# A change to a kernel

A Trainium2 kernel in raw Bass. Each change is traced through the code before it is run; then its result is given, and at the end why.

## The inputs

From the reference program:

~~~python
D_MODEL = 1024
BATCH = 1
SEQ = 512
DEPTH = 2
MEM_LEN = 256
D_FF = 2816
CONV_CH = 256
CONV_W = 31
SC_CH = 256
SC_W = 3
N_HEADS = 8
HEAD_DIM = 64
ATT_W = N_HEADS * HEAD_DIM
IDX_HEADS = 4
IDX_DIM = 64
TOPK_MAX = 256
Q_BLOCK = 128
ROPE_THETA = 10000.0
XA_HEADS = 4
XA_DIM = D_MODEL // XA_HEADS
MIX_W = CONV_CH + SC_CH + ATT_W
SPLIT_SIZES = (CONV_CH, CONV_CH,
               SC_CH, SC_CH, SC_CH,
               ATT_W, ATT_W, ATT_W,
               IDX_HEADS * IDX_DIM, IDX_DIM, IDX_HEADS)
N_IN = sum(SPLIT_SIZES)
SPLIT_POINTS = tuple(int(v) for v in np.cumsum(SPLIT_SIZES)[:-1])
IDX_SCALE = (IDX_HEADS ** -0.5) * (IDX_DIM ** -0.5)
RET_HEADS = 4
RET_QK_DIM = 64
RET_V_DIM = 128
RET_CHUNK = 128
DIFF_HEADS = 4
DIFF_HEAD_DIM = 64
DIFF_V_DIM = 2 * DIFF_HEAD_DIM
FFN_HIDDEN = ((int(math.ceil(8 * D_MODEL / 3)) + 255) // 256) * 256
NORM_EPS = 1e-6
RET_Q_W = RET_HEADS * RET_QK_DIM
RET_V_W = RET_HEADS * RET_V_DIM
DIFF_V_W = DIFF_HEADS * DIFF_V_DIM
def setup_inputs(seed=0):
    out = dict(first_inputs(seed))
    for name, value in second_inputs(seed + 1).items():
        if name != "x":
            out[name + "_2"] = value
    return out
def setup_inputs(seed=0):
    import zlib
    import numpy as np
    out = dict(_drawn_inputs(seed))
    spreads = {}
    factors = {'ffn1_norm': 3.291,
     'conf_ln_g': 4.903,
     'conf_ln_b': 4.841,
     'xa_norm': 8.0,
     'mem_norm': 8.0,
     'ffn2_norm': 5.337,
     'final_norm': 3.314,
     'ret_norm_2': 17.005,
     'diff_norm_2': 12.894,
     'ffn_norm_2': 2.979,
     'final_norm_2': 8.119}
    for name, (base, spread) in spreads.items():
        noise = np.random.default_rng([zlib.crc32(name.encode()), seed]).standard_normal(out[name].shape)
        drawn = base * np.exp(spread * noise) if base else spread * noise
        out[name] = __import__('jax').numpy.asarray(drawn.astype(out[name].dtype))
    for name, factor in factors.items():
        out[name] = (out[name] * factor).astype(out[name].dtype)
    return out
~~~

## The kernel

This version passes the check below. Parts that the changes do not touch are left out, as marked.

~~~python
import math
from contextlib import ExitStack, contextmanager, nullcontext
import numpy as np
import concourse.bass as bass
from concourse import mybir
F32 = mybir.dt.float32
F32R = mybir.dt.float32r
I32 = mybir.dt.int32
ACT = mybir.ActivationFunctionType
ALU = mybir.AluOpType
AX_X = mybir.AxisListType.X
P = 128
S = 512
D = 1024
F = 2816
KT = D // P
NQ = S // P
# ... lines 18 to 36 left out
C_ID, C_ONE, C_ROT, C_DIST, C_NEG, C_DEC, C_BIG, C_INV = 0, 128, 256, 384, 896, 1408, 1920, 2048
# ... lines 38 to 101 left out
def constants():
# ... lines 103 to 109 left out
    c[:, C_DIST:C_DIST + S] = dist
    c[:, C_NEG:C_NEG + S] = np.where(dist >= 0, 0.0, -BIG)
    c[:, C_DEC:C_DEC + S] = np.where(m - p >= 0, m - p, 1e9)
    c[:, C_BIG:C_BIG + P] = np.where(np.arange(P)[None, :] <= p, 0.0, BIG)
    inv = (10000.0 ** (-np.arange(0, 64, 2) / 64)).astype(np.float32)
    c[:, C_INV] = inv[np.arange(P) % 32] * np.where(np.arange(P) % 64 < 32, 1.0, -1.0)
    c[:, C_ONE:C_ONE + P] = 1.0
    return c
class At:
    def __init__(self, base, i=0):
        self.base, self.i = base, i
        self.slot, self.no, self.turn = base % RING, base + 4 * i, base // RING + i
    def plus(self, c):
        return At(self.base + c, self.i)
def swapped(n, c):
    return c if (n - c % 2) % RING < 3 else c ^ 1
class Chain:
    def __init__(self, sem):
        self.sem, self.base, self.k = sem, 0, 0
    def done(self, eng, ins):
        ins.then_inc(self.sem, 1)
        self.k += 1
        eng.wait_ge(self.sem, self.base + self.k)
    @contextmanager
    def loop(self, eng, start, end, per):
        base, k = self.base, self.k
        with eng.Fori(start, end) as i:
            self.base = base + (i - start) * per
            yield i
            assert self.k == k + per, f"per should be {self.k - k}"
        self.base, self.k = base, k + per * (end - start)
def two_blocks(nc, A, out):
    ctx = ExitStack()
    with ctx:
        def sb(name, shape, dt=F32):
            return ctx.enter_context(nc.sbuf_tensor(name, shape, dt))
        def sem(name):
            return ctx.enter_context(nc.semaphore(name))
# ... lines 148 to 153 stand in the diff
        rstd = sb("rstd", [P, S])
        small = sb("small", [P, 128])
# ... lines 156 to 161 stand in the diff
        sums = sb("sums", [P, 8 * HC])
        with ExitStack() as operands:
            u_hi, u_lo, h_hi, h_lo = (
                operands.enter_context(nc.sbuf_tensor(n, [P, KT * S], F32R)) for n in ("u_hi", "u_lo", "h_hi", "h_lo"))
        spare = sb("spare", [P, 4 * KT * S])
        U_HI, U_LO, H_HI = 0, KT, 2 * KT
        bank = [ctx.enter_context(nc.psum_tensor(f"bank{i}", [P, S], F32)) for i in range(8)]
        def from_slot(n):
            return [bank[(n + i) % RING] for i in range(RING)] + bank[RING:]
        def two_slots(w, p, k):
            slots = slice(p.slot, p.slot + 2) if p.slot < 3 else slice(0, RING, 3)
            return w[:, slots, k * P:(k + 1) * P]
        def block_at(p, t, banks=None):
            o = banks[t // 2] if banks else bank[(p.slot + t // 2) % RING]
            return o[:, t % 2 * 2 * P:t % 2 * 2 * P + 2 * P]
        def view(at, n):
            return mem[:, at:at + n]
        def tile(t, k, n=1):
            if isinstance(k, int):
                return t[:, k * S:(k + n) * S]
            return t[:, bass.ds(k * S, n * S)]
        def col(k):
            return par[:, k:k + 1] if isinstance(k, int) else par[:, bass.ds(k, 1)]
        def f32(ap):
            return ap.bitcast(F32)
        ident = const[:, C_ID:C_ID + P]
# ... lines 188 to 194 stand in the diff
        conv = [view(15108, S), view(15620, S)]
        gate_t, tanh_t, up_t = view(0, S), view(S, S), view(2 * S, S)
        kept, part_2, part_3 = view(3 * S, S), view(4 * S, HS), view(4 * S + HS, HS)
        w_sum = view(10752, 4 * HC)
        u_half = sums.rearrange("p (k s n) -> p k s n", s=2, n=HS)
        t_sum = [u_half[:, 0:4, 0, :], u_half[:, 0:4, 1, :], u_half[:, 4:8, 1, :], u_half[:, 4:8, 0, :]]
        t_sign = [1.0, 1.0, -1.0, 1.0]
        pair_s = [[tile(spare, U_HI + 2 * b + i) for i in range(2)] for b in range(4)]
        early_s = [[spare[:, S * k + at:S * k + at + P * (i + 1)] for k, at in to]
                   for i, to in enumerate((((H_HI, 0), (H_HI, P)), ((H_HI + 1, 0), (H_HI + 1, 2 * P)), ((3 * KT, 0), (3 * KT + 1, 0))))]
        def pair_of(i):
            return early_s[i] if i < 3 else pair_s[i % 4]
        px = [tile(spare, U_HI + 4 + i)[:, 0:MEM] for i in range(4)]
        q_t, k_t, v_t = view(0, 2048), view(2048, 2048), view(4096, 2048)
        work = [view(6144 + WTILES[t], P * (t + 1)) for t in range(NQ)]
        pt = [[view(7424 + 1664 * i, 2048) for i in range(2)],
              [spare[:, U_LO * S + 1664 * i:U_LO * S + 1664 * i + 2048] for i in range(2)]]
        q_idx = [view(7424 + S * h, S) for h in range(2)]
        halves = q_idx
        idx_halves = [view(2048 + S * i, S) for i in range(C_AV)]
        a_pad = [view(9472 + (PAD + S) * i, PAD + S) for i in range(2)]
        k_idx = view(10556, S)
        tap_t = [tile(spare, H_HI + 6 + i) for i in (0, 1, KT, KT + 1)]
        rot_c, rot_s, rstd_2 = (tile(spare, H_HI + i) for i in (4, 5, KT + 4))
        relu_t = [view(8448 + S * i, S) for i in range(2)]
        c_pad = [view(11520 + (SC_PAD + S) * i, SC_PAD + S) for i in range(2)]
        b_gate = [view(12548 + S * i, S) for i in range(2)]
        yb_t = [view(10752, S), b_gate[0]]
        sc_t = tap_t[0]
        qx = view(0, 4096)
        km, vm = view(4096, 2048), view(6144, 2048)
        mem_in = view(8192, 2048)
        ptx = [view(10240 + 1024 * i, 1024) for i in range(2)]
        dq_t, dk_t, dv_t = view(0, 1024), view(1024, 1024), view(2048, 2048)
        rq_t, rk_t, rv_t = view(4096, 1024), view(5120, 1024), view(6144, 2048)
        d_pt = [view(8192 + P * (t * (t + 1) // 2), P * (t + 1)) for t in range(NQ)]
        d_s = [[view(9472 + P * (t * (t + 1) + j * (t + 1)), P * (t + 1)) for j in range(2)] for t in range(NQ)]
# ... lines 232 to 246 left out
        j_diag, j_scale = y_buf[0], conv[1]
# ... lines 248 to 250 left out
        var, inv = small[:, 24:28], small[:, 28:32]
# ... lines 252 to 261 left out
        j_var, j_inv = ln_var, ln_inv
# ... lines 263 to 280 left out
        stat_mm, stat_var, stat_inv, stat_diag, stat_bc, rstd_set = (
            sem(n) for n in ("stat_mm", "stat_var", "stat_inv", "stat_diag", "stat_bc", "rstd_set"))
# ... lines 283 to 315 left out
        block = ctx.enter_context(nc.Block())
        @block.sync
        def _(sp_e):
            def load(p, w, l, k0, kn, c, width=P):
                sp_e.wait_ge(split, p.no + 1)
                dst = raw[:, p.slot, 0:kn * P].rearrange("p (k n) -> p k n", n=P)[:, :, 0:width]
                cols = slice(c, c + width) if isinstance(c, int) else bass.ds(c, width)
# ... lines 323 to 337 left out
            def load_plain(n, l, name, chunks, first=0, values=False):
                with sp_e.Fori(0, chunks // 4) as i:
                    for j in range(4):
                        load(At(n + j, i), W[name], l, 0, KT, (i * 4 + (first + (swapped(n + j, j) if values else j))) * P)
            sp_e.dma_start(const[:, 0:2 * P], A["consts"][:, 0:2 * P]).then_inc(first_in, 16)
# ... lines 343 to 367 left out
            sp_e.dma_start(const[:, 2 * P:C_N], A["consts"][:, 2 * P:C_N]).then_inc(setup_in, 16)
            for l in range(2):
# ... lines 370 to 383 left out
                load_plain(n + O_KV + 8, l, "xa_wkv", 8, first=8, values=True)
# ... lines 385 to 394 left out
                sp_e.dma_start(out[0, t * P:(t + 1) * P, :], y_out[:, t * D:(t + 1) * D]).then_inc(stored, 16)
            sp_e.wait_ge(stored, 16 * NQ)
        @block.tensor
        def _(pe):
            mm = nc.tensor.matmul
            def chunk(p, rhs_hi, rhs_lo, kn=KT, last=None, n=S, ks=None, order=None, to=None, after=None):
                order = order or range(kn)
                ks = ks or order
                if ks[0] == order[0]:
                    pe.wait_ge(split, p.no + RING + 1)
                    if after is None:
                        pe.wait_ge(taken, p.no + 1)
                    elif after is not FREE:
                        pe.wait_ge(taken, after + RING + 1)
                s = p.slot
                for k in ks:
                    if last is not None and k >= kn - 2:
                        pe.wait_ge(last[0], last[1] - (kn - 1 - k))
                    w = slice(k * P, (k + 1) * P)
                    r = slice(k * n, (k + 1) * n)
                    o = (to or bank[s])[:, 0:n]
                    mm(o, w_hi[:, s, w], rhs_hi[:, r], start=k == order[0], stop=False)
                    mm(o, w_hi[:, s, w], rhs_lo[:, r], start=False, stop=False)
                    ins = mm(o, w_lo[:, s, w], rhs_hi[:, r], start=False, stop=k == order[-1])
                if ks[-1] == order[-1]:
                    ins.then_inc(tiles, 1)
            def stat(q):
                pe.wait_ge(sq_sum, 8 * q - (q == 12))
                if q == 12:
                    pe.wait_ge(last_squared, 1)
                for t in range(NQ):
                    ins = mm(bank[7][:, t:t + 1], sumsq[:, t * P:(t + 1) * P], one, start=True, stop=q < 12)
                    if q == 12:
                        ins = mm(bank[7][:, t:t + 1], last_square[:, t * P:(t + 1) * P], one, start=False, stop=True)
                if q == 8:
                    for t in range(NQ):
                        ins = mm(bank[7][:, NQ + t:NQ + t + 1], j_sum[:, t * P:(t + 1) * P], one, start=True, stop=True)
# ... lines 432 to 438 stand in the diff
                    pe.wait_ge(u_ready, 8 * q + 6)
                chunk(p, u_hi, u_lo, last=last if j == 0 else None)
                if j == 0 and q and q != 8:
                    stat(q)
                if j == 1 and q and q != 8:
                    spread(q)
            def product(o, w, rhs):
                for k in range(KT // 2):
                    (wh, wl), (rh, rl) = w(k), rhs(k)
                    mm(o, wh, rh, start=k == 0, stop=False)
                    mm(o, wh, rl, start=False, stop=False)
                    ins = mm(o, wl, rh, start=False, stop=k == KT // 2 - 1)
                return ins
            def fast_pair(p, m, fast):
                p1 = p.plus(1)
                m1, m5 = bank[p.slot][:, 0:HS], bank[p.slot][:, HS:S]
                m2, m3 = bank[p1.slot][:, 0:HS], bank[p1.slot][:, HS:S]
                m6, m7, m4 = (bank[RING + i][:, 0:HS] for i in range(3))
                def plain_w(slot, half):
                    return lambda k: tuple(w[:, slot, half * HC + k * P:half * HC + (k + 1) * P] for w in (w_hi, w_lo))
                def summed_w(j):
                    return lambda k: tuple(w[:, j * HC + k * P:j * HC + (k + 1) * P] for w in (sum_hi, sum_lo))
                def plain_u(half, tokens):
                    return lambda k: tuple(u[:, (4 * half + k) * S + tokens * HS:(4 * half + k) * S + (tokens + 1) * HS]
                                           for u in (u_hi, u_lo))
                def summed_u(j):
                    return lambda k: (t_hi[:, j, k, :], t_lo[:, j, k, :])
                pe.wait_ge(split, p.no + RING + 1)
                pe.wait_ge(taken, p1.no + 1)
                product(m1, plain_w(p.slot, 0), plain_u(0, 0))
                product(m2, plain_w(p.slot, 1), plain_u(1, 0)).then_inc(tiles, 1)
                pe.wait_ge(t_split, T_COUNT * (fast + 1))
                pe.wait_ge(s_split, m + 2)
                product(m5, summed_w(S1), summed_u(T1)).then_inc(w_mm, 1)
                product(m6, summed_w(S2), summed_u(T2)).then_inc(w_mm, 1)
                product(m3, summed_w(S4), plain_u(1, 1)).then_inc(w_mm, 1)
                product(m7, summed_w(S3), summed_u(T3)).then_inc(w_mm, 1)
                pe.wait_ge(split, p1.no + RING + 1)
                product(m4, plain_w(p1.slot, 1), summed_u(T4)).then_inc(tiles, 1)
            def result_transpose(k):
# ... lines 479 to 481 left out
                for t in range(NQ):
                    ins = nc.tensor.transpose(bank[4 + k % 2][:, t * P:(t + 1) * P], z_in[:, k * S + t * P:k * S + (t + 1) * P], ident)
                ins.then_inc(x_tr, 1)
            def ffn(n, q, f, end=False):
                for g, (f0, fn) in enumerate(F_GROUPS):
                    if g == 0:
# ... lines 488 to 491 left out
                        for j in range(0 if q else 1, 4):
# ... lines 493 to 495 left out
                            if not q and j == 1:
                                pe.wait_ge(x_set, KT)
                                pe.wait_ge(par_in_set, 16 * 15)
                                for t in range(3):
                                    ins = nc.tensor.transpose(bank[6][:, t * P:(t + 1) * P], par_in[:, t * P:(t + 1) * P], ident)
# ... lines 501 to 532 left out
            def transposes(e, src, blocks, to, width=P):
                for j in range(blocks):
                    ins = nc.tensor.transpose(bank[to][:, j * P:(j + 1) * P], src[:, j * P:(j + 1) * P], ident)
                ins.then_inc(e, 1)
            def values(p, hi, lo, blocks, outs, last, n=S, after=None):
# ... lines 538 to 543 left out
                for t, o in zip(blocks, outs):
                    for k in range(KT):
                        u = slice(k * n + t * P, k * n + (t + 1) * P)
                        mm(o, hi[:, u], two_slots(w_hi, p, k), start=k == 0, stop=False)
                        mm(o, hi[:, u], two_slots(w_lo, p, k), start=False, stop=False)
                        ins = mm(o, lo[:, u], two_slots(w_hi, p, k), start=False, stop=k == KT - 1)
# ... lines 550 to 553 left out
            def values_half(n, c, hi, lo, to=None, after=None):
                p, blocks = At(n - c % 2), (2, 3) if c % 2 else (0, 1)
                values(p, hi, lo, blocks, [block_at(p, t, to) for t in blocks], NQ - 1, after=after)
            pe.wait_ge(first_in, 32)
            nc.tensor.transpose(bank[3][:, 0:2 * KT], par_in[0:2 * KT, 0:P], const[0:2 * KT, C_ID:C_ID + 2 * KT]).then_inc(par_tr, 1)
            for t in range(NQ):
                pe.wait_ge(x_landed[t], 16)
                for k in range(KT - 1):
                    if t == 0 and X_BANK[k] == 3:
                        pe.wait_ge(par_set, 1)
                    ins = nc.tensor.transpose(bank[X_BANK[k]][:, t * P:(t + 1) * P], x_in[:, t * D + k * P:t * D + (k + 1) * P], ident)
# ... lines 565 to 568 left out
            for t in range(NQ):
                k = KT - 1
                ins = nc.tensor.transpose(bank[X_BANK[k]][:, t * P:(t + 1) * P], x_in[:, t * D + k * P:t * D + (k + 1) * P], ident)
            ins.then_inc(x_tr, 1)
            for l in range(2):
# ... lines 574 to 577 left out
                for c in range(C_V2):
# ... lines 579 to 585 left out
                    if p == 1:
                        pe.wait_ge(taken, n0 + RING + 1)
                        for t in range(NQ):
                            ins = nc.tensor.transpose(bank[7][:, 4 * t:4 * t + 4], y_buf[0][64:68, t * P:(t + 1) * P],
                                                      const[64:68, C_ID + 64:C_ID + 68])
# ... lines 591 to 594 left out
                    if 3 <= p < 6:
                        for i in range(4 * p - 12, 4 * p - 8):
                            t, h = 1 + i // 4, i % 4
                            rows = slice(64 * (h % 2), 64 * (h % 2) + 64)
                            if i >= 4:
                                pe.wait_ge(idx_relu, 12 * l + i - 3)
                            mm(bank[I_BANK[i % 4]][:, 0:P * (t + 1)], q_idx[h // 2][rows, t * P:(t + 1) * P],
                               k_idx[rows, 0:P * (t + 1)], start=True, stop=True).then_inc(idx_mm, 1)
                s0, t0 = SCORES1 * l, TRANS1 * l
                def pv_pair(c):
# ... lines 605 to 609 left out
                    for j in range(NQ):
                        for e in range(2):
                            at = j * S + 64 * (2 * c + e)
                            ins = mm(turned[2][64 * e:64 * e + 64, j * P:S], v_t[:, at:at + 64],
# ... lines 614 to 617 left out
                for i in range(16 + LAG + 2):
                    if i < 16:
# ... lines 620 to 626 left out
                        for e in range(2):
                            rows = slice(64 * e, 64 * e + 64)
                            ins = mm(turned[D_BANK[i % 2][e]][:, 0:P * (t + 1)], q_t[rows, c * S + t * P:c * S + (t + 1) * P],
# ... lines 630 to 641 left out
                    for t in LATE_BLOCKS.get(i, ()):
                        values(At(n0 + C_V2), u_hi, u_lo, (t,), [block_at(At(n0 + C_V2), t)], NQ - 1)
                    if n >= 5 and n % 4 == 1:
                        pv_pair(n // 4 - 1)
                    if i == 6:
                        pe.wait_ge(taken, n0 + N_IN1 + RING)
                        pe.wait_ge(tap_added, ADDED * (l + 1))
                        mm(turned[3][:, :], ones, conv[0], start=True, stop=False)
                        mm(turned[3][:, :], ones, conv[1], start=False, stop=True).then_inc(ln_mean, 1)
                    if i == 9:
                        pe.wait_ge(ln_sq, 2 * l + 2)
                        for t in range(NQ):
                            for c in range(2):
                                ins = mm(turned[3][:, t:t + 1], y_buf[c][:, t * P:(t + 1) * P], one, start=c == 0, stop=c == 1)
                        ins.then_inc(ln_mm, 1)
                    if i == 12:
                        pe.wait_ge(ln_d, l + 1)
                        mm(turned[3][:, :], ones, rope_t, start=True, stop=True).then_inc(ln_bc, 1)
# ... lines 660 to 682 left out
                for c in range(8):
# ... lines 684 to 687 left out
                    if 2 <= c < 6:
# ... lines 689 to 692 left out
                        for k in range(2):
                            for t in range(2):
                                ins = nc.tensor.transpose(bank[S_BANK[r % 2]][:, (2 * k + t) * P:(2 * k + t + 1) * P],
                                                          mem_in[:, t * D + (2 * r + k) * P:t * D + (2 * r + k + 1) * P], ident)
# ... lines 697 to 700 left out
                for g in range(4):
                    p = At(n0 + 2 * g)
                    values(p, h_hi, h_lo, (0, 1), [bank[p.slot][:, 0:MEM], bank[p.slot][:, MEM:2 * MEM]], 1, n=MEM)
                s0, t0 = SCORES1 * l + 16, TRANS1 * l + 32
                pe.wait_ge(taken, n0 + RING)
                for i in range(16 + LAG + 2):
                    if i < 16:
# ... lines 708 to 713 left out
                        for c in range(2):
                            ins = mm(turned[S_BANK[i % 3]][:, 0:MEM], qx[:, (2 * h + c) * S + t * P:(2 * h + c) * S + (t + 1) * P],
# ... lines 716 to 723 left out
                    if n >= 5 and n % 4 == 1:
                        h = n // 4 - 1
                        pe.wait_ge(t_set, t0 + 4 * h + 4)
                        for d in range(2):
                            if 2 * h + d >= 3:
                                pe.wait_ge(o_ready, PV1 * l + 4 + 2 * h + d - 2)
                            for j in range(2):
                                ins = mm(turned[(2 * h + d + 1) % 3][:, :], vm[:, j * D + (2 * h + d) * P:j * D + (2 * h + d + 1) * P],
# ... lines 732 to 735 left out
            for l in range(2):
# ... lines 737 to 750 left out
                def d_scores(i):
# ... lines 752 to 757 left out
                    for j in range(2):
                        rows = slice(64 * j, 64 * j + 64)
                        ins = mm(bank[4 + j][:, 0:P * (t + 1)], dq_t[rows, at + t * P:at + (t + 1) * P],
# ... lines 761 to 771 left out
                def d_values(i):
# ... lines 773 to 781 left out
                    for j in range(t + 1):
                        ins = mm(bank[7][:, t * P:(t + 1) * P], d_pt[t][:, j * P:(j + 1) * P],
# ... lines 784 to 789 left out
                def r_scores(r):
# ... lines 791 to 797 left out
                    for x_ in range(2):
                        rows = slice(64 * x_, 64 * x_ + 64)
                        ins = mm(r_bank[x_][:, 0:S - j * P], rk_t[rows, e * S + j * P:e * S + (j + 1) * P],
                                 rq_t[rows, e * S + j * P:(e + 1) * S], start=True, stop=True)
                    ins.then_inc(r_mm, 1)
                def r_values(h):
# ... lines 804 to 807 left out
                    for t in range(NQ):
                        for j in range(t + 1):
                            ins = mm(r_bank[x_][:, t * P:(t + 1) * P], sd[x_][j][:, (t - j) * P:(t - j + 1) * P],
# ... lines 811 to 818 left out
                for c in range(24):
# ... lines 820 to 833 left out
                    if l == 0 and c == 4:
                        pe.wait_ge(j_diag_set, 1)
                        pe.wait_ge(rstd_set, q + 1)
                        mm(bank[7][:, :], ones, j_diag, start=True, stop=True).then_inc(j_bc, 1)
# ... lines 838 to 879 left out
        def _(act):
# ... lines 881 to 889 left out
            def keep_rstd(q):
                act.wait_ge(stat_bc, q + 1)
# ... lines 892 to 1028 left out
            for l in range(2):
# ... lines 1030 to 1036 left out
                for c in range(C_V2 + 1):
# ... lines 1038 to 1049 left out
                    if 0 <= p < C_AV:
                        act.wait_ge(idx_sined, C_AV * l + p + 1)
                        for h in range(4 if p else 2):
                            at, to = 32 * h, 32 * (h ^ 1)
                            act.dma_start(idx_halves[p][to:to + 32, :], y_buf[p % 2][at:at + 32, :]).then_inc(idx_changed[p], 16)
                    if C_Q <= p < C_V:
# ... lines 1056 to 1060 left out
                        for h in range(4):
                            at, to = 32 * h, 32 * (h ^ 1)
                            act.dma_start(halves[p % 2][to:to + 32, :], y_buf[p % 2][at:at + 32, :]).then_inc(changed[p % 2], 16)
                    if c in (C_AG, C_AG + 1):
                        act.wait_ge(taken, n0 + c + RING + 1)
                        a(y_buf[c % 2], y_buf[c % 2], ACT.Tanh, scale=0.5).then_inc(a_tanh, 1)
# ... lines 1067 to 1081 left out
                    if C_V <= c < C_V2:
                        values_stored(2 * l, n0 + c, c - C_V, v_t, inv)
# ... lines 1084 to 1090 left out
                for i in range(16 + LAG + 3):
# ... lines 1092 to 1104 left out
                    if i in (15, 16):
# ... lines 1106 to 1110 left out
                        a(y_buf[c], conv[c], ACT.Tanh, scale=0.5).then_inc(ln_t, 1)
# ... lines 1112 to 1120 left out
                    if i in (2, 4):
                        c = C_V2 + i // 2 - 1
                        values_stored(2 * l, n0 + c, c - C_V, v_t, inv, more=False)
# ... lines 1124 to 1188 left out
            for l in range(2):
# ... lines 1190 to 1193 left out
                token_scale = inv if l else j_inv
                def decays(e):
                    if e:
                        act.wait_ge(r_dec, 8 * l + 4)
                    for x_ in range(2):
                        a(decay_t[x_], const[:, C_DEC:C_DEC + S], ACT.Exp, scale=LOG_GAMMA[2 * e + x_]).then_inc(dec_set, 1)
# ... lines 1200 to 1227 left out
                for c in range(24):
# ... lines 1229 to 1236 left out
                    if c == 2:
                        act.wait_ge(stat_diag, q + 1)
# ... lines 1239 to 1273 left out
                        r_round(0)
                    if c in VALUES2 and c % 2:
                        step(At(L + c - 1))
                        step(At(L + c))
                r_round(1)
                for h in (2, 3):
                    r_copy(h)
                for h in (2, 3):
                    r_round(h)
                plain_finish(L + O2_OUT, 9 + 2 * l, G_FFNN2 + 8 * l)
                ffn(L + O2_FFN, 9 + 2 * l, 4 + l, G_ATTN2 + 8 * (l + 1), more=l == 0)
            act.wait_ge(stat_inv, 13)
            act.wait_ge(x_set, 24)
            for t in range(2):
                yt = y_out[:, t * D:(t + 1) * D]
                a(yt, yt, ACT.Copy, scale=inv[:, t:t + 1]).then_inc(y_scaled[t], 1)
        @block.vector
        def _(v):
            tt, ts, stt = nc.vector.tensor_tensor, nc.vector.tensor_scalar, nc.vector.scalar_tensor_tensor
            chain = Chain(chain_v)
            def rest_of_weights(p, ahead=RING):
                v.wait_ge(rounded, p.no + ahead + 1)
                tt(w_lo[:, p.slot, :], raw[:, p.slot, :], f32(w_hi[:, p.slot, :]), ALU.subtract).then_inc(split, 1)
            def rest(dst_hi, dst_lo, src, scale, e):
                stt(dst_lo, src, scale, f32(dst_hi), ALU.mult, ALU.subtract).then_inc(e, 1)
            def scaled(dst, p, factor=1.0, src=None):
                v.wait_ge(tiles, p.no + 1)
                stt(dst, (src or bank[p.slot])[:, :], factor, rstd[:, :], ALU.mult, ALU.mult).then_inc(taken, 1)
            def values_taken(v0, n, c, dst, scales, to=None, more=True):
                p, at = At(n - 1), 3 * S + c // 2 * 2 * P
                v.wait_ge(tiles, p.no + 2)
                v.wait_ge(v_set, v0 + c // 2 * 3 + 3)
                ts(dst[:, at:at + 2 * P], block_at(p, 3, to), scales[:, 3:4], None, ALU.mult).then_inc(taken, 2)
                if more:
                    rest_of_weights(p)
                    rest_of_weights(p.plus(1))
            def make_diag(values, to, e):
# ... lines 1311 to 1316 stand in the diff
                if q == 8:
                    chain.done(v, ins)
                    chain.done(v, nc.vector.reciprocal(j_var, var))
                    chain.done(v, stt(j_var, bank[7][:, NQ:2 * NQ], 1.0 / D, j_var, ALU.mult, ALU.mult))
                    ins = ts(j_var, j_var, EPS, None, ALU.add)
                ins.then_inc(stat_var, 1)
# ... lines 1323 to 1329 stand in the diff
                v.wait_ge(u_rounded, k + 8 * q + 1)
                rest(tile(u_hi, k), tile(u_lo, k), tile(x, k), col(gain), u_ready)
            def rest_of_sums(m):
                v.wait_ge(s_rounded, m + 1)
                tt(sum_lo[:, :], w_sum, f32(sum_hi[:, :]), ALU.subtract).then_inc(s_split, 1)
            def summed(q, j):
                t0 = T_COUNT * FAST[q]
                b11, b12, b22, b21 = t_sum
                if j == T1:
                    v.wait_ge(t_src, KT * (FAST[q] + 1))
                    ins = tt(b11, b11, b12, ALU.subtract)
                elif j == T3:
                    v.wait_ge(t_made, t0 + 1)
                    ins = tt(b12, b22, b12, ALU.subtract)
                elif j == T2:
                    ins = tt(b22, b22, b11, ALU.add)
                else:
                    v.wait_ge(t_made, t0 + 3)
                    ins = tt(b21, b22, b21, ALU.subtract)
                ins.then_inc(t_made, 1)
            def rest_of_summed(q, j):
                v.wait_ge(t_rounded, T_COUNT * FAST[q] + j + 1)
                stt(t_lo[:, j], t_sum[j], t_sign[j], f32(t_hi[:, j]), ALU.mult, ALU.subtract).then_inc(t_split, 1)
            def residual(p, k, factor):
                v.wait_ge(tiles, p.no + 1)
                stt(tile(x, k), bank[p.slot][:, :], factor, tile(x, k), ALU.mult, ALU.add).then_inc(taken, 1)
            def result(k):
                v.wait_ge(x_tr, 8 + k + 1)
                nc.vector.tensor_copy(y_out.rearrange("p (t d) -> p t d", t=NQ)[:, :, k * P:(k + 1) * P],
                                      bank[4 + k % 2][:, :].rearrange("p (t n) -> p t n", n=P)).then_inc(x_set, 1)
            def ffn(n, q, f, gain, factor, more=True):
                for g, (f0, fn) in enumerate(F_GROUPS):
                    fast = quick(q, g)
                    def gate(p, f_at):
                        if f_at is not None:
                            v.wait_ge(f_ready, F_TILES * f + (f_at - 1) + 1)
                        v.wait_ge(tiles, p.no + 1)
                        tt(gate_t, bank[p.slot][:, :], rstd[:, :], ALU.mult).then_inc(taken, 1)
                    def up(p, f_at, h_at):
# ... lines 1369 to 1371 left out
                        chain.done(v, stt(gate_t, tanh_t, 1.0, gate_t, ALU.add, ALU.mult))
# ... lines 1373 to 1385 left out
                    def fast_up(p, m, f_at, h_at):
                        v.wait_ge(w_mm, m * 4 + 8)
                        chain.done(v, tt(part_3, bank[RING + 1][:, 0:HS], part_2, ALU.add))
                        stt(up_t[:, HS:S], part_3, -1.0, kept[:, HS:S], ALU.mult, ALU.subtract)
                        v.wait_ge(tiles, p.no + 1)
                        chain.done(v, stt(up_t[:, 0:HS], part_3, -1.0, bank[RING + 2][:, 0:HS], ALU.mult, ALU.subtract))
                        tt(up_t, up_t, rstd[:, :], ALU.mult).then_inc(taken, 1)
                        v.wait_ge(f_tanh, F_TILES * f + f_at + 1)
                        chain.done(v, stt(gate_t, tanh_t, 1.0, gate_t, ALU.add, ALU.mult))
# ... lines 1395 to 1443 left out
                        for k in range(5, KT):
                            result(k)
                        continue
                    after = q + 1 if end else q + g
                    with out_turns(v, after if end or not after else None) as turn:
                        for i in (turn if (end or not after) and after in FAST else [turn]):
                            for j in range(4):
                                if not (q or g):
                                    v.wait_ge(t_src, i * 4 + j + 1)
                                residual(At(n + j, i), i * 4 + j, factor)
                                rest_of_weights(At(n + j, i))
                                if not (q or g):
                                    k = i * 4 + j
                                    if k in (3, 4, 5, 6):
                                        rest_of_summed(q, T_ORDER[k - 3])
                                    if k in (2, 3, 4, 5):
                                        summed(q, T_ORDER[k - 2])
                                if end:
                                    finish(q + 1, i * 4 + j, i * 4 + (gain + j))
                    n = n + 8
            def plain_finish(n, q, gain):
                with out_turns(v, q) as turn:
                    for i in (turn if q in FAST else [turn]):
                        for j in range(4):
                            residual(At(n + j, i), i * 4 + j, 1.0)
                            rest_of_weights(At(n + j, i))
                            finish(q, i * 4 + j, i * 4 + (gain + j))
            def normalise(i, p, s_at):
                v.wait_ge(p_exp, s_at + 1)
                chain.done(v, nc.vector.reciprocal(row_inv[i % 4], row_sum[i % 4]))
                ts(p, p, row_inv[i % 4], None, ALU.mult).then_inc(p_norm, 1)
            v.sem_inc(split, RING)
            v.sem_inc(taken, RING)
            v.sem_inc(s_made, 2)
            v.sem_inc(s_split, 1)
            v.sem_inc(w_mm, 4)
            v.wait_ge(par_tr, 1)
# ... lines 1481 to 1486 stand in the diff
            for j in (1, 2):
                rest_of_weights(At(j), 0)
            v.wait_ge(x_squared, NQ)
# ... lines 1490 to 1496 stand in the diff
                chain.done(v, tt(pr, pr, lam_in[:, (2 * i + 1) * P:(2 * i + 2) * P], ALU.mult))
                ins = nc.vector.tensor_reduce(lam_s[:, 2 * i:2 * i + 2], pr.rearrange("p (l d) -> p l d", l=2), AX_X, ALU.add)
                if i == 0:
                    chain.done(v, ins)
            ins.then_inc(par_set, 1)
            chain.done(v, nc.vector.tensor_copy(ang, pos_i))
            chain.done(v, ts(ang, ang, const[:, C_INV:C_INV + 1], None, ALU.mult))
            chain.done(v, ts(turns, ang, 1.0 / (2 * math.pi), ROUND, ALU.mult, ALU.add))
            chain.done(v, ts(turns, turns, ROUND, None, ALU.subtract))
            chain.done(v, stt(ang, turns, -TWO_PI[0], ang, ALU.mult, ALU.add))
            chain.done(v, stt(ang, turns, -TWO_PI[1], ang, ALU.mult, ALU.add))
            stt(cos_t[:, :], turns, -TWO_PI[2], ang, ALU.mult, ALU.add).then_inc(tab_set, 1)
            def tables():
                v.wait_ge(lam_exp, 1)
                chain.done(v, tt(neg_lam, lam_s[:, 2:4], lam_s[:, 0:2], ALU.subtract))
                for l in range(2):
                    chain.done(v, ts(neg_lam[:, l:l + 1], neg_lam[:, l:l + 1], -LAM_INIT[l], None, ALU.add))
                v.wait_ge(par_tr, 2)
                chain.done(v, nc.vector.tensor_copy(par[:, 2 * KT:G_N], bank[6][:, 2 * KT:G_N]))
                ts(par[:, G_DW:G_DWB], par[:, G_DW:G_DWB], 0.5, None, ALU.mult)
                for l in range(2):
                    ts(par[:, G_DIF + l:G_DIF + l + 1], par[:, G_DIF + l:G_DIF + l + 1], 1.0 - LAM_INIT[l], None, ALU.mult)
                tt(par[:, G_JOINT:G_JOINT + KT], par[:, G_FINAL:G_FINAL + KT], par[:, G_ATTN2:G_ATTN2 + KT], ALU.mult)\
                    .then_inc(par_set, 1)
                v.wait_ge(tab_sin, 1)
                chain.done(v, stt(cos_t[:, :], sin_t[:, :], -2.0, sin_t[:, :], ALU.mult, ALU.mult))
                chain.done(v, ts(cos_t[:, :], cos_t[:, :], 1.0, None, ALU.add))
                stt(sin_t[:, :], sin_t[:, :], 2.0, cos_half, ALU.mult, ALU.mult).then_inc(tab_set, 1)
                v.wait_ge(par_set, 3)
            for l in range(2):
                L = L1_AT[l]
                turned = from_slot(L + O_OUT)
                ffn(L, 4 * l, 2 * l, G_MIX + 8 * l, 0.25)
                n0, q, r0 = L + O_MIX, 4 * l + 1, ROPES * l
                def rotary(p, dst, factor=1.0, rows=P):
                    at = At(n0 + p)
                    v.wait_ge(tiles, at.no + 1)
                    tt(y_buf[p % 2][0:rows, :], bank[at.slot][0:rows, :], rot_s[0:rows, :], ALU.mult).then_inc(idx_sined, 1)
                    if rows < P:
                        tt(y_buf[0][64:68, :], bank[at.slot][64:68, :], rstd[64:68, :], ALU.mult)
                    stt(dst[0:rows, :], bank[at.slot][0:rows, :], factor, rot_c[0:rows, :], ALU.mult, ALU.mult).then_inc(taken, 1)
# ... lines 1538 to 1541 left out
                def sine_and_cosine(p, factor=1.0):
                    at = At(n0 + p)
                    v.wait_ge(tiles, at.no + 1)
                    tt(y_buf[p % 2], bank[at.slot][:, :], rot_s, ALU.mult).then_inc(sined, 1)
                    stt(bank[at.slot][:, :], bank[at.slot][:, :], factor, rot_c, ALU.mult, ALU.mult).then_inc(cosined, 1)
                def combine_halves(p, dst, factor):
                    v.wait_ge(changed[p % 2], 64 * (4 * l + (p - C_Q) // 2 + 1))
                    v.wait_ge(cosined, 8 * l + p - C_Q + 1)
                    stt(dst, halves[p % 2], factor, bank[At(n0 + p).slot][:, :], ALU.mult, ALU.add).then_inc(taken, 1)
# ... lines 1551 to 1560 left out
                def take(c):
# ... lines 1562 to 1570 left out
                    elif c < C_BG:
                        scaled(y_buf[c % 2], at)
# ... lines 1573 to 1591 left out
                for c in range(C_V2):
# ... lines 1593 to 1602 left out
                    if c == 2:
                        combine(0, k_idx, rows=64)
                        v.wait_ge(wi_tr, l + 1)
                        ts(w_idx, bank[7][:, 0:16], 1.0 / 16, None, ALU.mult).then_inc(wi_set, 1)
# ... lines 1607 to 1613 left out
                    elif (c - C_V) % 2:
                        top_rounds(rounds_before(c - 1), rounds_before(c))
                        values_taken(10 * l, n0 + c, c - C_V, v_t, inv, more=False)
# ... lines 1617 to 1621 left out
                    if 3 <= p < 6:
                        for i in range(4 * p - 12, 4 * p - 8):
# ... lines 1624 to 1628 left out
                            base = work[t] if h else const[:, C_NEG + S - n:C_NEG + S]
                            stt(work[t], relu_t[i % 2][:, 0:n], w_idx[:, 4 * t + h:4 * t + h + 1], base, ALU.mult, ALU.add)\
                                .then_inc(idx_add, 1)
                        v.wait_ge(idx_add, 12 * l + 4 * p - 8)
                    if p in (C_AG, C_AG + 1):
# ... lines 1634 to 1636 left out
                        stt(ap, y_buf[p % 2], 1.0, ap, ALU.add, ALU.mult).then_inc(a_glu, 1)
# ... lines 1638 to 1645 left out
                for i in range(16 + LAG + 4):
                    if i == 3:
                        reciprocals(2).then_inc(r_inv, 1)
                    if i < 16:
# ... lines 1650 to 1656 left out
                        mask = work[t] if t else const[:, C_BIG:C_BIG + P]
# ... lines 1658 to 1662 left out
                    if 1 <= i < 17:
# ... lines 1664 to 1666 left out
                        elif i > EARLY:
                            chain.done(v, reciprocals(i - 1))
                            for e in range(2):
                                p_ = pair_of(i - 1)[e][:, 0:n]
                                ins = ts(p_, p_, row_inv[2 * b + e], None, ALU.mult)
# ... lines 1672 to 1674 left out
                    if i == 5:
                        values_taken(10 * l, n0 + C_V2 + 1, 3, v_t, inv, more=False)
# ... lines 1677 to 1687 left out
                    if i == 7:
                        v.wait_ge(ln_mean, l + 1)
                        for c in range(2):
                            stt(conv[c], turned[3][:, :], -1.0 / 256, conv[c], ALU.mult, ALU.add).then_inc(ln_cent, 1)
                    if i == 10:
                        v.wait_ge(ln_mm, l + 1)
                        ts(ln_var, turned[3][:, 0:NQ], 1.0 / 256, LN_EPS, ALU.mult, ALU.add).then_inc(ln_v, 1)
                    if i == 11:
                        v.wait_ge(ln_i, l + 1)
                        make_diag(ln_inv, rope_t, ln_d)
# ... lines 1698 to 1701 left out
                    if i in (16, 17):
                        c = i - 16
                        v.wait_ge(ln_t, 2 * l + c + 1)
                        stt(conv[c], y_buf[c], 1.0, conv[c], ALU.add, ALU.mult).then_inc(a_glu, 1)
# ... lines 1706 to 1711 left out
                for c in range(8):
# ... lines 1713 to 1720 left out
                    if c == 1:
                        v.wait_ge(mem_i, l + 1)
                        for t in range(2):
                            mt = mem_in[:, t * D:(t + 1) * D]
                            ins = ts(mt, mt, mem_inv[:, t:t + 1], None, ALU.mult)
                        ins.then_inc(mem_n, 1)
                    if 3 <= c < 7:
                        r = c - 3
                        for k in range(2 * r, 2 * r + 2):
                            v.wait_ge(gm_rounded, 8 * l + 2 * r + 2)
                            ks = slice(k * MEM, (k + 1) * MEM)
# ... lines 1732 to 1765 left out
            for l in range(2):
# ... lines 1767 to 1770 left out
                token_scale = inv if l else j_inv
# ... lines 1772 to 1784 left out
                def d_reduce(i):
                    h, t = divmod(i, NQ)
                    n = P * (t + 1)
                    if t == 0:
                        chain.done(v, stt(bias_t, const[:, C_DIST:C_DIST + S], SLOPE[h], const[:, C_NEG:C_NEG + S],
                                          ALU.mult, ALU.subtract))
# ... lines 1791 to 1797 left out
                def d_normalise(i):
# ... lines 1799 to 1803 left out
                    chain.done(v, ts(r1_, r1_, neg_lam[:, l:l + 1], None, ALU.mult))
                    chain.done(v, ts(p1, p1, r1_, None, ALU.mult))
                    stt(p0, p0, r0_, p1, ALU.mult, ALU.add).then_inc(p_norm, 1)
# ... lines 1807 to 1816 left out
                def variance(sums, e):
                    ts(sums, sums, 1.0 / P, EPS, ALU.mult, ALU.add).then_inc(e, 1)
                def gate(h):
                    v.wait_ge(g_tanh, 4 * l + h + 1)
                    chain.done(v, stt(gate_s[h], tanh_g[h % 2], 1.0, gate_s[h], ALU.add, ALU.mult))
                def gated(h):
                    v.wait_ge(r_out, 4 * l + h + 1)
                    stt(z_t[h], z_t[h], 0.5, gate_s[h], ALU.mult, ALU.mult).then_inc(r_gated, 1)
# ... lines 1825 to 1827 left out
                for c in range(24):
# ... lines 1829 to 1852 left out
                    if l == 0 and 4 <= c < 12:
# ... lines 1854 to 1856 left out
                        stt(tile(x, k), tile(x, k), col(G_FINAL + k), j_scale, ALU.mult, ALU.mult).then_inc(x_set, 1)
# ... lines 1858 to 1886 left out
            ts(var, bank[7][:, 0:NQ], 1.0 / D, EPS, ALU.mult, ALU.add).then_inc(stat_var, 1)
            v.wait_ge(stat_inv, 13)
            v.wait_ge(x_set, 24)
            for t in range(2, NQ):
                yt = y_out[:, t * D:(t + 1) * D]
                ts(yt, yt, inv[:, t:t + 1], None, ALU.mult).then_inc(y_scaled[t], 1)
        @block.gpsimd
        def _(pool):
            tt, ts = nc.gpsimd.tensor_tensor, nc.gpsimd.tensor_scalar
            chain = Chain(chain_p)
            def add_square(k):
                chain.done(pool, tt(square, tile(x, k), tile(x, k), ALU.mult))
                tt(sumsq, sumsq, square, ALU.add).then_inc(sq_sum, 1)
# ... lines 1900 to 1916 left out
            def norm_inv(q):
                pool.wait_ge(stat_var, q + 1)
                if q == 8:
                    chain.done(pool, tt(j_inv, j_var, minus_half[:, 0:NQ], ALU.pow))
                tt(inv, var, minus_half[:, 0:NQ], ALU.pow).then_inc(stat_inv, 1)
            def fast_sums(n, q):
                fast = FAST[q]
                pool.wait_ge(stat_diag, q + 1)
# ... lines 1925 to 1949 left out
            for l in range(2):
# ... lines 1951 to 1969 left out
                for c in range(2):
                    g = G_SC + 2 * SC_TAPS * l + c
                    chain.done(pool, ts(yb_t[c], c_pad[c][:, 0:S], col(g), None, ALU.mult))
                    for j in (1, 2):
                        chain.done(pool, ts(sc_t, c_pad[c][:, j:j + S], col(g + 2 * j), None, ALU.mult))
# ... lines 1975 to 1977 left out
                for c in range(2):
                    pool.wait_ge(ln_cent, 2 * l + c + 1)
                    tt(y_buf[c], conv[c], conv[c], ALU.mult).then_inc(ln_sq, 1)
# ... lines 1981 to 1985 left out
                chain.done(pool, ts(mem_var, mem_var, 1.0 / D, EPS, ALU.mult, ALU.add))
# ... lines 1987 to 1992 left out
            for l in range(2):
# ... lines 1994 to 2000 left out
                for h in range(2):
                    power(d_var, slice(4 * h, 4 * h + 4), d_var_set, 4 * l + h + 1, d_inv_set)
                power(r_var, slice(0, 8), r_var_set, 2 * l + 1, r_inv_set)
                for h in (2, 3):
                    power(d_var, slice(4 * h, 4 * h + 4), d_var_set, 4 * l + h + 1, d_inv_set)
                power(r_var, slice(8, 16), r_var_set, 2 * l + 2, r_inv_set)
# ... lines 2007 to 2040 left out
~~~

## The check

Each version is built for the chip and then run in the instruction-level simulator with its race detector on. The run must end, and the outputs must be finite and agree with the reference within bounds. A version can fail by a data race, a semaphore race, a deadlock, NaN or inf, wrong values, a read of memory that it has not written, or a refusal by the build. The simulator fills memory that was never written with NaN and refuses most reads of bytes that still belong to an earlier tile.

## Change 1, to the kernel above

~~~diff
--- before.py
+++ after.py
@@ -148,6 +148,9 @@
         x = sb("x", [P, KT * S])
         raw = sb("raw", [P, RING, CH])
         w_hi, w_lo = sb("w_hi", [P, RING, CH], F32R), sb("w_lo", [P, RING, CH], F32R)
+        with ExitStack() as operands:
+            before_ones = operands.enter_context(nc.sbuf_tensor("before_ones", [P, C_ONE], F32))
+            ones_r = operands.enter_context(nc.sbuf_tensor("ones_r", [P, P], F32R))
         const = sb("const", [P, C_N])
         par = sb("par", [P, G_N])
         cos_t, sin_t = sb("cos_t", [P, S]), sb("sin_t", [P, S])
@@ -156,6 +159,10 @@
         with ExitStack() as operands:
             before_t = operands.enter_context(nc.sbuf_tensor("before_t", [P, 5 * S], F32))
             t_hi, t_lo = (operands.enter_context(nc.sbuf_tensor(n, [P, 4, KT // 2, HS], F32R)) for n in ("t_hi", "t_lo"))
+            after_t = operands.enter_context(nc.sbuf_tensor("after_t", [P, 14084 - 10752], F32))
+            diag_hi = operands.enter_context(nc.sbuf_tensor("diag_hi", [P, S], F32R))
+            after_hi = operands.enter_context(nc.sbuf_tensor("after_hi", [P, S], F32))
+            diag_lo = operands.enter_context(nc.sbuf_tensor("diag_lo", [P, S], F32R))
         mem = sb("mem", [P, 16140])
         with ExitStack() as operands:
             sum_hi, sum_lo = (operands.enter_context(nc.sbuf_tensor(n, [P, 4 * HC], F32R)) for n in ("sum_hi", "sum_lo"))
@@ -188,7 +195,7 @@
         ones = const[:, C_ONE:C_ONE + P]
         one = const[:, C_ONE:C_ONE + 1]
         y_buf = [view(13572, S), view(14084, S)]
-        square, diag = y_buf
+        square = y_buf[0]
         last_square = view(15108, S)
         rope_t = view(14596, S)
         sumsq = rope_t
@@ -432,7 +439,8 @@
                 ins.then_inc(stat_mm, 1)
             def spread(q):
                 pe.wait_ge(stat_diag, q + 1)
-                mm(bank[7][:, :], ones, diag, start=True, stop=True).then_inc(stat_bc, 1)
+                mm(bank[7][:, :], ones_r[:, :], diag_hi[:, :], start=True, stop=False)
+                mm(bank[7][:, :], ones_r[:, :], diag_lo[:, :], start=False, stop=True).then_inc(stat_bc, 1)
             def first_two(p, q, j, **kw):
                 last = (u_ready, 8 * q + 8)
                 if j == 0:
@@ -1311,6 +1319,14 @@
                 for t in range(NQ):
                     ins = ts(to[:, t * P:(t + 1) * P], ident, values[:, t:t + 1], None, ALU.mult)
                 ins.then_inc(e, 1)
+            def split_diag(values):
+                for t in range(NQ):
+                    ins = ts(diag_hi[:, t * P:(t + 1) * P], ident, values[:, t:t + 1], None, ALU.mult)
+                chain.done(v, ins)
+                for t in range(NQ):
+                    at = slice(t * P, (t + 1) * P)
+                    ins = stt(diag_lo[:, at], ident, values[:, t:t + 1], f32(diag_hi[:, at]), ALU.mult, ALU.subtract)
+                ins.then_inc(stat_diag, 1)
             def norm_scale(q):
                 v.wait_ge(stat_mm, q)
                 ins = ts(var, bank[7][:, 0:NQ], 1.0 / D, EPS, ALU.mult, ALU.add)
@@ -1323,7 +1339,7 @@
                 v.wait_ge(stat_inv, q + 1)
                 if q == 8:
                     chain.done(v, tt(j_inv, j_inv, inv, ALU.mult))
-                make_diag(j_inv if q == 8 else inv, diag, stat_diag)
+                split_diag(j_inv if q == 8 else inv)
                 if q == 8:
                     make_diag(inv, j_diag, j_diag_set)
             def finish(q, k, gain):
@@ -1481,6 +1497,7 @@
             nc.vector.tensor_copy(par[:, 0:2 * KT], bank[3][:, 0:2 * KT]).then_inc(par_set, 1)
             v.wait_ge(par_set, 1)
             rest_of_weights(At(0), 0)
+            nc.vector.tensor_copy(ones_r[:, :], ones)
             for k in range(KT):
                 v.wait_ge(u_rounded, k + 1)
                 rest(tile(u_hi, k), tile(u_lo, k), bank[X_BANK[k]][:, :], col(G_FFN1 + k), u_ready)
@@ -1490,7 +1507,7 @@
             ts(var, var, 1.0 / D, EPS, ALU.mult, ALU.add).then_inc(stat_var, 1)
             rest_of_weights(At(3), 0)
             v.wait_ge(stat_inv, 1)
-            make_diag(inv, diag, stat_diag)
+            split_diag(inv)
             v.wait_ge(setup_in, 16 * 6)
             for i in range(2):
                 pr = lam_in[:, 2 * i * P:(2 * i + 1) * P]
~~~

### Trace

1. The diff in order.
- Allocation before `const`: a temporary stack with `before_ones` (128 fp32 columns) and `ones_r` (128 F32R columns), released before `const`.
- Temporary stack before `mem`: adds `after_t` (3332 columns), `diag_hi` (512), `after_hi` (512) and `diag_lo` (512).
- `square = y_buf[0]`; the name `diag` goes.
- `spread`: one fp32 matmul into bank 7 becomes two F32R matmuls, with `stat_bc` on the second.
- New `split_diag(values)`: four `ts`, one chain wait, four `stt`, then `stat_diag`.
- `norm_scale` and the q = 0 setup call it in place of `make_diag`.
- Vector setup: `tensor_copy(ones_r[:, :], ones)` after `rest_of_weights(At(0), 0)`.

2. Addresses by `const`. `before_ones` fills columns 0..127 of the released range and `ones_r` fills 128..255. `const` then starts at the same base. `C_ONE` is 128, so `ones_r` is the same bytes as `ones`. `const` spans past column `C_INV` = 2048, so the temporaries fit inside it and the footprint does not grow.

3. Addresses by `mem`. `before_t` is 5*512 = 2560 columns. `t_hi` and `t_lo` are 4*4*256 = 4096 each, which gives 10752. `after_t` adds 14084-10752, ending at 14084. `diag_hi` is about 14084..14595, nearly the bytes of `y_buf[1]`, the old `diag`. `after_hi` is about 14596..15107, over `rope_t` and `sumsq`, and is never accessed. `diag_lo` is about 15108..15619, nearly the bytes of `conv[0]` and `last_square`. The end, about 15620, is below 16140, so the footprint does not grow here either.

4. Who writes `ones_r` before PE reads it? The DMA `const[:, 0:2 * P]` increments `first_in`. PE does `pe.wait_ge(first_in, 32)`, then the transpose that increments `par_tr`, and Vector does `v.wait_ge(par_tr, 1)` before the copy. The data has therefore landed. The copy rewrites 1.0 with 1.0, source and destination identical, so no shifted overlap exists.

5. The copy carries no semaphore. Does PE see it finished? Vector later executes `split_diag(inv)`, whose last `stt` increments `stat_diag`, and `spread` waits for `stat_diag` q + 1. The Trainium skill describes the Vector queue as strict FIFO, with an engine-attached update firing on completion. A chain wait and several instructions lie between. PE's early transposes read only identity columns below 128. `one` is read in `stat` from q = 1 on, after outputs that depend on the first spread. No printed PE read of columns 128..255 meets the copy.

6. `split_diag` by hand. For t = 0 the first `ts` writes `diag_hi[:, 0:128]` = round(ident * inv[:, 0]). The loop ends at columns 384..511. `chain.done(v, ins)` waits on the fourth `ts`. The skill warns that back-to-back Vector operations do not make a read-after-write safe; here the wait follows the last writer of the FIFO queue, so all four blocks are complete. Then `stt` forms ident * inv - hi into `diag_lo`. Sign: `ALU.mult, ALU.subtract` gives exact minus hi, the same form as `rest`. Off the diagonal both are 0.

7. Does the extra `chain.done` disturb the chain count? `Chain.loop` asserts its `per`. `norm_scale(q)` waits on constant values such as `stat_mm, q` and already has q == 8-only chain steps, so it fits once per q outside a runtime loop. Its call sites are left out. Python increments `k` and the wait together, so an unrolled call stays consistent.

8. `spread` on bank 7. The first matmul has `start=True` over 512 fp32 columns, exactly 2 KiB; the second has `start=False` and adds. PE matmuls complete in program order, so `stat_bc` on the second covers both. All four operands are F32R, stationary 128 x 128, moving 128 x 512. The result is hi + lo, summed against exact ones, with an error well below that of a single rounded operand. The statistics in bank 7 columns 0..3 (and 4..7 for q = 8) are read by Vector before `stat_var`, and `stat_diag` follows `stat_inv`, so overwriting them is ordered.

9. Does `diag_lo` destroy a live `conv[0]`? In mix, q = 4l + 1, `diag_lo` is written before `spread` in the first two chunks. `conv[0]` is convolved from `a_pad`, whose gated values come from `scaled(y_buf[c % 2], at)`, which reads `rstd`; `rstd` follows `stat_bc`. So the new `conv[0]` write comes after the PE read. The later reads (i = 6, 7 and 16 among them) precede the end of the out projection. The norm for q = 4l + 2 needs the residual squares of that projection, so `conv[0]` is consumed by then.

10. Does it hit `last_square` or the joint norm? `last_square` is read only at q == 12, and the end uses `var` and `inv` with no printed `split_diag`. At q == 8 `stat` reads `j_sum` before `stat_mm`, and `split_diag` waits on the statistics first. `j_diag` is `y_buf[0]` (13572..14083), which does not meet `diag_lo`; `j_scale` is `conv[1]` (15620..16131). The q == 8 call passes `j_inv` after its chained product, and `make_diag(inv, j_diag, j_diag_set)` stays.

11. Other printed views at 15108..15619: `b_gate` ends at 13572, `c_pad` at 12548, `w_sum` below 14084, `ptx` at 12288, and the last `d_s` piece at 12032. None reaches it. The definitions of `decay_t`, `bias_t`, `gate_s`, `lam_in`, `par_in`, `turns` and `x_in` are left out. `lam_in` is read after the q = 0 diagonal, and `decays` has little waiting, so these are among the places where an overlap could hide. No printed line shows one.

12. Reuse of the pair by the next norm. `split_diag` for q + 1 writes after `stat_inv`, downstream of results scaled with `rstd` from `spread(q)`, so PE has finished reading the old pair. `square` keeps its `y_buf[0]` bytes, apart from both.

13. Operand legality. Vector writes F32R in SBUF as it does for `u_lo`. All inputs start at partition 0, so no quadrant mismatch arises. GpSimd touches none of the new names.

14. Forecast: a pass. The riskiest new access is `diag_lo` over `conv[0]`; it is closed in mix by the `rstd` dependence through `stat_bc` and afterwards by the consumed projection. The residual risk is a view in the left-out definitions.

Verdict before the run: it passes the check (chance of passing: 77 in 100).

### Result

The version read memory that it had not written, or went out of bounds.

~~~text
RuntimeError: Attempt to read data for sbuf tensor const (id: 12) accessed memory that's potentially conflicting with
  - ones_r (line 153, 
~~~

## Trying a fix

The message names two tensors: the reader is const (id: 12), and the bytes belong to ones_r, allocated at line 153; the rest is cut. before_ones takes 128 columns, so ones_r covers columns 128..255 of const, exactly C_ONE. The added tensor_copy into ones_r makes ones_r their last writer. The values are still 1.0, but ones and one remain const views, read afterwards by stat, the ln_mean, ln_mm and ln_bc matmuls and the j_diag matmul. The first such printed read is stat(1). A repair that keeps the overlap must read those bytes, once copied, only through ones_r until they are written again under the name const. A separate ones_r needs 128 more columns, and the printed tensors already nearly fill 224 KiB. Redefining both names through f32 mends every use at once; only the copy's source stays in const.

~~~diff
--- before.py
+++ after.py
@@ -193,6 +193,6 @@
             return ap.bitcast(F32)
         ident = const[:, C_ID:C_ID + P]
-        ones = const[:, C_ONE:C_ONE + P]
-        one = const[:, C_ONE:C_ONE + 1]
+        ones = f32(ones_r[:, :])
+        one = f32(ones_r[:, 0:1])
         y_buf = [view(13572, S), view(14084, S)]
         square = y_buf[0]
@@ -1498,5 +1498,5 @@
             v.wait_ge(par_set, 1)
             rest_of_weights(At(0), 0)
-            nc.vector.tensor_copy(ones_r[:, :], ones)
+            nc.vector.tensor_copy(ones_r[:, :], const[:, C_ONE:C_ONE + P])
             for k in range(KT):
                 v.wait_ge(u_rounded, k + 1)
~~~

Every use of ones and one now names the tensor that last wrote the bytes, and the F32 view keeps the plain matmuls as they were. The printed PE readers follow a stat_diag wait, so they follow the copy. No space or count changes. The risk is a left-out early use of either name before the copy, or a left-out mem view over diag_hi or diag_lo that the first error hid. Chance of passing: 82 in 100.

The patched version passed the check.

The run confirms that reading `ones` and `one` through `ones_r` ends the refusal; it was not run on a chip. The patch only quiets the check: addresses, the value 1.0 and order stay as they were, and no part of the change is given up. The two hunks were tested together only. "the printed tensors already nearly fill 224 KiB" rests on sizes in left-out lines, such as `C_N`, `G_N` and `HC`, and no run tested it. "The printed PE readers follow a stat_diag wait" rests on a left-out line too: `first_two` calls `spread` only for q other than 0 and 8, and the call of `spread(0)` is not printed.

## Why change 1 failed

The check's rule decides the case: most reads are refused where the bytes belong to another tensor, whatever their value. Before the change these columns were written by DMA and read only under the name `const`, so no other owner existed.

Source and destination of the copy coincide exactly, so a chip would read 1.0 under either name (not run). Only the checker objects.

The trace in hindsight. Step 4 stopped short. It found, rightly, that "The copy rewrites 1.0 with 1.0" and closed on the value, although step 2 had already shown that `ones_r` is the same bytes as `ones`. It asked who writes before `ones_r` is read, but no step asked who owns the bytes when `const` is read afterwards.

Step 5 came closest: it named `one` in `stat` from q = 1 on, but treated that read as a question of order only. The unchanged `one = const[:, C_ONE:C_ONE + 1]`, beside the new copy into `ones_r`, showed the refusal before the run.

Step 14 therefore gave a false forecast, a pass, and named the wrong riskiest access: `diag_lo` over `conv[0]` also stands in the patched version, which passed. The sums in step 11 hold on recount.

To carry over. When a change lays a second tensor over live bytes and writes through it, list every later read of those bytes under the old name that comes before they are written again under that name: this simulator refuses most such reads even if the values are identical.
